# A change to a kernel

A Trainium2 kernel in Tile. Each change is traced through the code before it is run; then its result is given, and at the end why.

## The inputs

From the reference program:

~~~python
D_MODEL = 1024
BATCH = 1
SEQ = 512
DEPTH = 1
CTX_LEN = 256
GRID_W = 64
S5_WIDTH = D_MODEL // 4
S5_CH_PER_GROUP = 16
S5_GROUPS = S5_WIDTH // S5_CH_PER_GROUP
S5_STATE = 64
CONV_HEAD_DIM = 64
CONV_WIDTH = D_MODEL - S5_WIDTH
CONV_HEADS = CONV_WIDTH // CONV_HEAD_DIM
CONV_ROW_WIDTH = CONV_WIDTH // 2
CONV_TAPS = 3
D_MIX = S5_WIDTH + CONV_WIDTH
D_IN_PROJ = S5_WIDTH + 3 * CONV_WIDTH
N_EXPERT_GROUPS = 4
EXPERTS_PER_GROUP = 4
N_EXPERTS = N_EXPERT_GROUPS * EXPERTS_PER_GROUP
TOP_K_IN_GROUP = 2
D_EXPERT = D_MODEL // 2
N_MOD = 6
RMS_EPS = 1e-6
DT_MIN = 1e-3
DT_MAX = 1e-1
kernel_name = 'hybrid_s5_shortconv_hmoe_prefix_dit'
~~~

The reference program's inputs, by name, type and shape:

~~~text
x: float32 [1, 512, 1024]
c: float32 [1, 1024]
ctx: float32 [1, 256, 1024]
c_ctx: float32 [1024]
w_mod: float32 [1, 1024, 6144]
b_mod: float32 [1, 6144]
norm1_g: float32 [1, 1024]
norm2_g: float32 [1, 1024]
w_in: float32 [1, 1024, 2560]
s5_lambda_re: float32 [1, 2, 16, 64]
s5_lambda_im: float32 [1, 2, 16, 64]
s5_log_dt: float32 [1, 2, 16]
s5_b_re: float32 [1, 2, 16, 64, 16]
s5_b_im: float32 [1, 2, 16, 64, 16]
s5_c_re: float32 [1, 2, 16, 16, 64]
s5_c_im: float32 [1, 2, 16, 16, 64]
s5_d: float32 [1, 256]
w_glu: float32 [1, 256, 256]
b_glu: float32 [1, 256]
conv_w: float32 [1, 3, 768]
w_out: float32 [1, 1024, 1024]
router_group_w: float32 [1, 1024, 4]
router_group_b: float32 [1, 4]
router_expert_w: float32 [1, 1024, 16]
router_expert_b: float32 [1, 16]
expert_w1: float32 [1, 16, 1024, 512]
expert_w3: float32 [1, 16, 1024, 512]
expert_w2: float32 [1, 16, 512, 1024]
final_g: float32 [1024]
~~~

## The kernel

This version passes the check below. Parts that the changes do not touch are left out, as marked.

~~~python
from contextlib import ExitStack
import concourse.bass as bass
import concourse.tile as tile
from concourse import mybir
from concourse._compat import with_exitstack
F32 = mybir.dt.float32
F32R = mybir.dt.float32r
BF = mybir.dt.bfloat16
I32 = mybir.dt.int32
AF = mybir.ActivationFunctionType
OP = mybir.AluOpType
KB = 256
CAP = 96
@with_exitstack
def layer_kernel(
    ctx_: ExitStack, tc, x, c, ctx, c_ctx, w_mod, b_mod, norm1_g, norm2_g, w_in, s5_lambda_re,
    s5_lambda_im, s5_log_dt, s5_b_re, s5_b_im, s5_c_re, s5_c_im, s5_d, w_glu, b_glu, conv_w, w_out,
    router_group_w, router_group_b, router_expert_w, router_expert_b, expert_w1, expert_w3,
    expert_w2, final_g, out, dbg=None,
):
    nc = tc.nc
    V, S, P, T, D = nc.vector, nc.scalar, nc.gpsimd, nc.tensor, nc.sync
    X_AXIS = mybir.AxisListType.X
    def dump(name, ap):
        if dbg is not None and name in dbg:
            D.dma_start(dbg[name], ap)
# ... lines 27 to 29 left out
    def dap(t, off, dims):
        return bass.AP(tensor=t.tensor, offset=t.offset + off, ap=dims)
# ... lines 32 to 35 left out
    psp = ctx_.enter_context(tc.tile_pool(name="psp", bufs=1, space=bass.MemoryType.PSUM))
    drp = ctx_.enter_context(tc.tile_pool(name="drp", bufs=1, space=bass.MemoryType.DRAM))
    made = {}
    def at(kb, shape, part=128, dt=F32):
        n = 1
        for q in shape:
            n *= q
        off = int(round(kb * 1024))
        assert off + 4 * n <= AR_KB * 1024, (kb, shape)
        key = (off, n, dt)
        if key not in made:
            made[key] = nc.alloc_sbuf_tensor_at(f"b{off}_{n}_{len(made)}", [128, n], dt, offset=base + off).ap()
        a = made[key][0:part]
        if len(shape) == 1:
            return a
        names = "abcdef"[:len(shape)]
        kw = {names[i]: shape[i] for i in range(1, len(shape))}
        return a.rearrange(f"p ({' '.join(names)}) -> p {' '.join(names)}", **kw)
    def atr(kb, shape, part=128):
        return at(kb, shape, part, F32R)
    def f32(a):
        return a.bitcast(F32)
    def split(x_, hi, lo, e=None):
        S.activation(hi, x_, AF.Copy)
        return (e or V).tensor_sub(lo, x_, f32(hi))
    bank = [psp.tile([128, 512], F32, name=f"bank{i}") for i in range(8)]
# ... lines 62 to 64 left out
    def nb(g="w"):
        b = bank[groups[g][bctr[g] % len(groups[g])]]
        bctr[g] += 1
        return b
    def ct(shape, dt, name):
        return cst.tile(shape, dt, name=name)
    def mm(o, l, r, start, stop):
        T.matmul(o, l, r, start=start, stop=stop)
    def mm3(o, xh, xl, wh, wl, start, stop, w_first=False):
        for n, (a, b) in enumerate(((xh, wh), (xl, wh), (xh, wl))):
            l, r = (b, a) if w_first else (a, b)
            T.matmul(o, l, r, start=start and n == 0, stop=stop and n == 2)
# ... lines 77 to 80 left out
    R_F = R_MIN = R_SBD = 16
    R_HC, R_FC, R_H = 32, 40, 48
    R_CA, R_T, R_W, R_V, R_U, R_TMP = 64, 82, 90, 102, 114, 124
    R_CONV, R_SM = 133, 138
    R_YT = R_MINT = 147
    R_RING, R_HI, R_MOD, R_ODD = 163, 175, 187, 195
    vec = at(R_ODD, [128], part=16)
    vec2 = at(R_ODD + 0.5, [128], part=44)
    XC = [at(R_X + 4 * i, [1024]) for i in range(4)] + [at(R_HC + 4 * i, [1024]) for i in range(2)]
    wm_slot = [at(R_RING + 4 * i, [2, 512]) for i in range(8)]
    R2 = at(R_ODD + 1, [128], part=32)
    LD = ct([128, 2, 8], F32, "LD")
    Bt = at(R_SM, [2, 2, 8, 16])
    Braw, Craw, Crr = (at(q, [2, 2048], part=16) for q in (R_MINT, R_CA, R_F))
    def x_rows(o, i):
        for j in range(2):
            D.dma_start(o[j * 64:(j + 1) * 64], dap(x, (2 * i + j) * 1024, [[8192, 64], [1, 1024]]))
    def load_mod(q):
        D.dma_start(wm_slot[q % 8], dap(w_mod, q % 8 * 128 * 6144 + q // 8 * 512, [[6144, 128], [1024, 2], [1, 512]]))
    def load_x(i):
        x_rows(XC[i], i)
    def load_c(i):
        for j in range(4):
            D.dma_start(XC[4 + i][j * 32:(j + 1) * 32], dap(ctx, (4 * i + j) * 1024, [[8192, 32], [1, 1024]]))
    S.dma_start(vec[0:8], dap(c, 0, [[128, 8], [1, 128]]))
    S.dma_start(vec[8:16], dap(c_ctx, 0, [[128, 8], [1, 128]]))
# ... lines 107 to 112 stand in the diff
            r0 = (ri * 2 + d) * 8
            S.dma_start(R2[r0:r0 + 8].rearrange("r (a p) -> r a p", a=2), dap(src, d * 1024, [[64, 8], [512, 2], [1, 64]]))
    for g in range(2):
        S.dma_start(LD[g * 64:(g + 1) * 64], dap(s5_log_dt, g * 8, [[0, 64], [16, 2], [1, 8]]))
# ... lines 117 to 123 stand in the diff
    hi_u = [atr(72 + 4 * i, [8, 128]) for i in range(2)]
    def w_load(t, off):
# ... lines 126 to 133 stand in the diff
    load_x(1)
    load_mod(4)
    load_mod(5)
    load_x(2)
    load_x(3)
    load_mod(6)
# ... lines 140 to 145 stand in the diff
    V.tensor_scalar(tri, jp, 0.0, None, op0=OP.is_gt)
    ones_b = ct([128, 128], BF, "ones_b")
    V.memset(ones_b, 1.0)
    ones_f = ct([128, 128], F32, "ones_f")
    V.memset(ones_f, 1.0)
    dcol = ct([32, 8], F32, "dcol")
    for g in range(2):
        P.dma_start(dcol[g * 16:(g + 1) * 16], dap(s5_d, g * 128, [[1, 16], [16, 8]]))
    def tr(o, i, n=None):
        n = i.partition_size() if n is None else n
        T.transpose(o, i, ident[0:n, 0:n])
# ... lines 157 to 162 left out
        V.tensor_scalar(o.bitcast(I32), v[0].bitcast(I32), 1, None, op0=OP.logical_shift_right)
# ... lines 164 to 174 left out
    sc = ct([128, 16], F32, "sc")
    S.activation(sc, b[:, 0:16], AF.Silu)
    S.dma_start(vec2[0:16], dap(b_mod, 0, [[128, 16], [1, 128]]))
    S.dma_start(vec2[16:24], dap(norm1_g, 0, [[128, 8], [1, 128]]))
# ... lines 179 to 191 stand in the diff
    def group(k):
        return slice(k % 4 * 32, k % 4 * 32 + 32)
    mb = [None, None]
    def mod_pair(half, kp):
        if kp == 0:
            mb[:] = [nb("v"), nb("v")]
        for s in range(2):
            for k in (2 * kp, 2 * kp + 1):
                mm(mb[s][group(k)], scp[:, k], wm_slot[k][:, s], k < 4, k >= 4)
# ... lines 201 to 203 left out
    def mod_rows_out(half):
        V.tensor_copy(mrow[:, half, 0], mb[0])
        S.activation(mrow[:, half, 1], mb[1], AF.Copy)
    def mod_columns(half):
        b = nb("v")
        for s in range(2):
            for m4 in range(4):
                mm(b[:, (s * 4 + m4) * 2:(s * 4 + m4) * 2 + 2], mrow[:, half, s, m4 * 128:(m4 + 1) * 128], sel, True, True)
        hs = slice(half * 4, half * 4 + 4)
        for s in range(2):
            V.tensor_add(modT[:, s * 8 + half * 4:s * 8 + half * 4 + 4],
                         b[:, s * 8:s * 8 + 8].rearrange("p (m s) -> p m s", s=2),
                         vT[:, 16 + s * 8 + half * 4:20 + s * 8 + half * 4, None].to_broadcast([128, 4, 2]))
        V.scalar_tensor_tensor(Asc[:, hs], modT[:, 8 + half * 4:12 + half * 4], 1.0,
                               vT[:, 32 + half * 4:36 + half * 4, None].to_broadcast([128, 4, 2]),
# ... lines 219 to 224 left out
        V.tensor_scalar(n, xc, 1.4426950408889634, MAGIC, op0=OP.mult, op1=OP.add)
# ... lines 226 to 229 left out
        V.tensor_scalar(q, r, cs[6], None, op0=OP.mult)
        for k in range(5, -1, -1):
            V.scalar_tensor_tensor(q, q, cs[k], r, op0=OP.add, op1=OP.mult)
        V.tensor_scalar(n, n, 127.0, 0.0, op0=OP.add, op1=OP.max)
        V.tensor_scalar(xc.bitcast(I32), n, 8388608.0, None, op0=OP.mult)
        V.scalar_tensor_tensor(o, q, 1.0, xc, op0=OP.add, op1=OP.mult)
    def vsincos(so, co, th, t):
        k, r, r2, ps_, pc_, q = t
        V.tensor_scalar(k, th, 0.6366197723675814, MAGIC, op0=OP.mult, op1=OP.add)
# ... lines 239 to 244 left out
        V.scalar_tensor_tensor(ps_, ps_, 0.0, r2, op0=OP.add, op1=OP.mult)
        V.scalar_tensor_tensor(ps_, ps_, -1.6666654611e-1, r2, op0=OP.add, op1=OP.mult)
        V.scalar_tensor_tensor(ps_, ps_, 1.0, r, op0=OP.add, op1=OP.mult)
        yield
        V.tensor_scalar(pc_, r2, 2.443315711809948e-5, -1.388731625493765e-3, op0=OP.mult, op1=OP.add)
        V.scalar_tensor_tensor(pc_, pc_, 0.0, r2, op0=OP.add, op1=OP.mult)
        V.scalar_tensor_tensor(pc_, pc_, 4.166664568298827e-2, r2, op0=OP.add, op1=OP.mult)
        V.scalar_tensor_tensor(pc_, pc_, -0.5, r2, op0=OP.add, op1=OP.mult)
        V.tensor_scalar(pc_, pc_, 1.0, None, op0=OP.add)
        V.tensor_scalar(q, k, 0.25, -0.375, op0=OP.mult, op1=OP.add)
        V.tensor_scalar(q, q, MAGIC, None, op0=OP.add)
        V.tensor_scalar(q, q, -MAGIC, None, op0=OP.add)
        V.scalar_tensor_tensor(q, q, -4.0, k, op0=OP.mult, op1=OP.add)
        V.tensor_scalar(r, q, 1.0, None, op0=OP.is_equal)
        V.scalar_tensor_tensor(r2, q, 3.0, r, op0=OP.is_equal, op1=OP.add)
# ... lines 260 to 263 left out
        V.tensor_scalar(k, q, 2.0, None, op0=OP.is_ge)
        V.tensor_scalar(k, k, -2.0, 1.0, op0=OP.mult, op1=OP.add)
        V.tensor_mul(so, so, k)
        V.scalar_tensor_tensor(k, q, 2.0, r, op0=OP.is_equal, op1=OP.add)
# ... lines 268 to 296 left out
        for ri in range(2):
# ... lines 298 to 301 left out
        for ri in range(2):
# ... lines 303 to 305 left out
        for ri in range(2):
# ... lines 307 to 373 left out
    def s5_input(d):
        mt1 = at(R_V, [8, 8, 16])
        mt2 = at(R_V + 4, [8, 8, 16])
        sl = slice(7, None, -1) if d == 0 else slice(0, 8)
# ... lines 378 to 383 left out
        for ri in range(2):
# ... lines 385 to 401 left out
    def s5_output(d):
        ct1 = at(R_TMP, [4, 9, 16])
        ct2 = at(R_TMP + 2.25, [4, 9, 16])
        for q in range(2):
# ... lines 406 to 408 left out
            sl = slice(None, None, -1) if d else slice(0, 9)
# ... lines 410 to 432 left out
    def s5_inside_mm(d):
        for g4 in range(2):
# ... lines 435 to 444 left out
            else:
                S.activation(Kt[:, gq, 0:7], bv[:, :, 0:7], AF.Copy)
# ... lines 447 to 455 left out
    def run(g, n):
        for _ in range(n):
            if next(g, 0) == 0:
                return
# ... lines 460 to 465 left out
        S.activation(junk, XC[i], AF.Square, accum_out=ssq[:, i:i + 1])
    def roots(i0, n):
        rsqrt(rsx[:, i0:i0 + n], ssq[:, i0:i0 + n], rtx[:, 0:4 * n])
    def scaled_rows(i):
        S.activation(XC[i], XC[i], AF.Copy, scale=rsx[:, i:i + 1])
    Fall = at(R_F, [8, 512])
    F = [Fall[:, k].rearrange("p (a b) -> p a b", a=8) for k in range(8)]
    L = [atr(R_L + 2 * k, [8, 64]) for k in range(8)]
    H = [atr(R_H + 2 * k, [8, 64]) for k in range(8)]
    FC = [at(R_FC + k, [8, 32]) for k in range(8)]
    LC = [atr(R_FC + k, [8, 32]) for k in range(8)]
    HC = [atr(R_HC + k, [8, 32]) for k in range(8)]
    def turned_rows(i):
        for g in range(2):
# ... lines 480 to 483 left out
            if g == 0:
                S.activation(o_, i_, AF.Copy)
            else:
                V.tensor_copy(o_, i_)
    def modulated_input(k):
        S.activation(H[k], F[k], AF.Identity, scale=Asc[:, k, 0:1], bias=modT[:, k, 0:1])
        V.tensor_scalar(F[k], F[k], Asc[:, k, 0:1], modT[:, k, 0:1], op0=OP.mult, op1=OP.add)
        V.tensor_sub(L[k], F[k], f32(H[k]))
    small_ = s5_small()
    s5_turn_lam()
    run(small_, 1)
# ... lines 495 to 497 left out
    run(small_, 1)
# ... lines 499 to 505 left out
    run(small_, 1)
# ... lines 507 to 517 left out
    run(small_, 1)
# ... lines 519 to 528 left out
    run(small_, 1)
# ... lines 530 to 533 left out
    mod_pair(1, 3)
    mod_rows_out(1)
    for n in range(2):
        split(raw_u[n], hi_u[n], low_u[n])
# ... lines 538 to 558 stand in the diff
    ud = drp.tile([256, 768], F32, name="ud")
    ul, uc = [bank[5], bank[6]], bank[4]
# ... lines 561 to 567 stand in the diff
    for i in range(4, 6):
        scaled_rows(i)
    block_split(0)
    for k in range(8):
        for n in range(2):
            mm3(ul[n].rearrange("p (j c) -> p j c", j=8), H[k], L[k], hi_u[n][:, k], low_u[n][:, k], k == 0, k == 7, True)
    for k2 in range(4):
        b = nb("a")
        for k in range(2):
            for i in range(2):
                tr(b[:, k * 256 + i * 128:k * 256 + (i + 1) * 128], XC[4 + i][:, (2 * k2 + k) * 128:(2 * k2 + k + 1) * 128])
        for k in range(2):
            q = 2 * k2 + k
            S.activation(flat(FC[q]), b[:, k * 256:(k + 1) * 256], AF.Identity, scale=Asc[:, q, 1:2], bias=modT[:, q, 1:2])
    for n in range(2):
        S.activation(uT[:, n, :, 32:96], ul[n].rearrange("p (j c) -> p j c", j=8), AF.Copy)
    for q in range(8):
        split(FC[q], HC[q], LC[q])
    def u_context():
        for n in range(2):
            for k in range(8):
                mm3(uc[:, n * 256:(n + 1) * 256].rearrange("p (j c) -> p j c", j=8), HC[k], LC[k],
                    hi_u[n][:, k], low_u[n][:, k], k == 0, k == 7, True)
        for n in range(2):
            S.activation(uT[:, n, :, 0:32], uc[:, n * 256:(n + 1) * 256].rearrange("p (j c) -> p j c", j=8), AF.Copy)
            P.dma_start(ud[n * 128:(n + 1) * 128, :], uT[:, n].rearrange("p a b -> p (a b)"))
        for j in range(8):
            P.dma_start(U[j * 16:(j + 1) * 16, :, 64:160], dap(ud, j * 96, [[768, 16], [768 * 16, 16], [1, 96]]))
    YPOS = [0, 1, 7, 6, 5, 4, 3, 2]
    Y = [at(R_YT + 2 * YPOS[k], [512]) for k in range(8)]
    z3 = lambda q: q.rearrange("p (j c) -> p j c", j=8)
    ext = [at(R_CONV + 2.5 * i, [10, 64]) for i in range(2)]
    for i in range(2):
        P.memset(ext[i], 0.0)
    zb = {}
# ... lines 603 to 609 stand in the diff
        e, o, bo = ext[n % 2], z3(Y[2 + n]), z3(zb[i])
        w3 = [vT[:, 42 + tp * 6 + n:43 + tp * 6 + n] for tp in range(3)]
        if nm == "c":
            S.activation(e[:, 1:9], bo, AF.Copy)
        if nm == "v":
            V.tensor_mul(e[:, 1:9], e[:, 1:9], bo)
            S.activation(o, e[:, 1:9], AF.Copy, scale=w3[1])
            if n < 3:
                r8v = lambda a: a.rearrange("p (r c) -> p r c", c=8)
                S.activation(r8v(e[:, 0])[:, :, 1:8], r8v(e[:, 8])[:, :, 0:7], AF.Copy)
                S.activation(r8v(e[:, 9])[:, :, 0:7], r8v(e[:, 1])[:, :, 1:8], AF.Copy)
# ... lines 621 to 633 left out
    def s5_drive(h):
        if h == 0:
            S.activation(U[:, :, 0:64], U[:, :, 96:160], AF.Copy)
        for gp in range(4 * h, 4 * h + 4):
            b = nb("s")
            for d in range(2):
                for ri in range(2):
                    for g in range(2):
                        gg = g * 8 + gp
                        rhs = U[:, gg, 64:160] if d == 0 else U[:, gg, 0:96]
                        o = (d * 2 + ri) * 96
                        mm(b[g * 64:(g + 1) * 64, o:o + 96], Min[:, d, ri, gp, g * 64:(g + 1) * 64], rhs, True, True)
            bv = b[:, 0:384].rearrange("p (d r c) -> p d r c", d=2, r=2)
            S.activation(Vv[:, 0, :, gp], bv[:, 0], AF.Copy)
            S.activation(Vv[:, 1, :, gp], bv[:, 1, :, ::-1], AF.Copy)
        if h == 1:
            P.memset(Sbd, 0.0)
    def s5_scan(d):
# ... lines 652 to 662 left out
        S.activation(T2, r8[:, d * 8:d * 8 + 8, None].to_broadcast([128, 8, 96]), AF.Copy)
# ... lines 664 to 666 left out
        V.tensor_tensor_scan(f2(vR), f2(T2), f2(T1), 0.0, op0=OP.mult, op1=OP.add)
        yield 2.1
        V.tensor_tensor_scan(f2(vI), f2(T2), f2(T3), 0.0, op0=OP.mult, op1=OP.add)
# ... lines 670 to 672 left out
        sl = slice(0, 64) if d == 0 else slice(63, None, -1)
# ... lines 674 to 676 left out
        for g in range(2):
            ps_ = slice(g * 64, g * 64 + 64)
            V.tensor_sub(Sbd[ps_, d, 0, :, g * 64:g * 64 + 64], o1[ps_, :, sl], o2[ps_, :, sl])
# ... lines 680 to 683 left out
        for g in range(2):
            ps_ = slice(g * 64, g * 64 + 64)
            V.scalar_tensor_tensor(Sbd[ps_, d, 1, :, g * 64:g * 64 + 64], o1[ps_, :, sl], -1.0,
                                   o2[ps_, :, sl], op0=OP.mult, op1=OP.subtract)
# ... lines 688 to 691 left out
    def s5_rows(g4):
        b = nb("s")
        for g in range(4):
            gp = g4 * 4 + g
            o = b[:, g * 128:(g + 1) * 128]
            for d in range(2):
                for ri in range(2):
                    mm(o, Sbd[:, d, ri, gp], CA[:, d, ri, gp, 1 - d:9 - d].rearrange("p a b -> p (a b)"),
                       d == 0 and ri == 0, False)
            for gg in range(2):
                mm(b[gg * 64:(gg + 1) * 64, g * 128:(g + 1) * 128], U[:, gg * 8 + gp, 96:160],
                   Tz[:, gg * 8 + gp], False, True)
        S.activation(ys[:, g4 * 4:g4 * 4 + 4].rearrange("p g h -> p (g h)"), b, AF.Copy)
# ... lines 705 to 714 left out
    def s5_gelu_turned():
        for j4 in range(2):
# ... lines 717 to 719 left out
            S.activation(gT[:, :, j4 * 4:j4 * 4 + 4, :], b.rearrange("p (j a c) -> p a j c", j=4, a=2), AF.Copy)
    def s5_glu():
        for mo in range(2):
            b = nb("s")
            for ki in range(2):
                mm(b, wg[:, ki, mo * 128:(mo + 1) * 128], gT[:, ki].rearrange("p j c -> p (j c)"), ki == 0, ki == 1)
            S.activation(sg[:, mo], b, AF.Sigmoid, bias=vT[:, 40 + mo:41 + mo])
            V.tensor_mul(Y[mo], gT[:, mo].rearrange("p j c -> p (j c)"), sg[:, mo])
    accp = [at(32 + 4 * q, [1024]) for q in range(4)]
    acc = [accp[q // 2][:, q % 2 * 512:q % 2 * 512 + 512] for q in range(8)]
# ... lines 730 to 763 stand in the diff
    tab = drp.tile([6 * CAP * 16, 4], I32, name="tab")
    colF = ct([128, 4], F32, "colF")
    P.iota(colF, pattern=[[128, 4]], base=0, channel_multiplier=1, allow_small_or_imprecise_dtypes=True)
    eI = ct([128, 16], F32, "eI")
    P.iota(eI, pattern=[[1, 16]], base=0, channel_multiplier=0, allow_small_or_imprecise_dtypes=True)
    dec = ct([128, 4], F32, "dec")
    P.iota(dec, pattern=[[-1, 4]], base=4, channel_multiplier=0, allow_small_or_imprecise_dtypes=True)
    slotI = ct([128, CAP], F32, "slotI")
    P.iota(slotI, pattern=[[1, CAP]], base=0, channel_multiplier=0, allow_small_or_imprecise_dtypes=True)
    dumpF = ct([128, 1], F32, "dumpF")
    P.iota(dumpF, pattern=[[0, 1]], base=512, channel_multiplier=1, allow_small_or_imprecise_dtypes=True)
# ... lines 775 to 780 stand in the diff
    wr = ct([128, 8, 20], F32, "wr")
    wr_g = at(197, [2, 16])
    wr_e = at(197.25, [2, 64])
    P.dma_start(wr_g, dap(router_group_w, 0, [[16, 128], [2048, 2], [1, 16]]))
    P.dma_start(wr_e, dap(router_expert_w, 0, [[64, 128], [8192, 2], [1, 64]]))
    V.tensor_copy(wr[:, :, 0:4], wr_g.rearrange("p h (j n) -> p (h j) n", j=4))
    V.tensor_copy(wr[:, :, 4:20], wr_e.rearrange("p h (j n) -> p (h j) n", j=4))
    def chunk(q):
        return slice(q // 4 * 512 + q % 4, q // 4 * 512 + 512, 4)
    rb = ct([128, 20], F32, "rb")
    P.dma_start(rb[:, 0:4], dap(router_group_b, 0, [[0, 128], [1, 4]]))
    P.dma_start(rb[:, 4:20], dap(router_expert_b, 0, [[0, 128], [1, 16]]))
# ... lines 793 to 796 left out
    w13 = [[(src[0, e, k2 // 2 * 512:(k2 // 2 + 1) * 512].rearrange("(p j) f -> p j f", j=4)
             [:, k2 % 2 * 2:k2 % 2 * 2 + 2], [2, 512]) for src in (expert_w1, expert_w3) for k2 in range(4)] for e in range(16)] + [[]]
# ... lines 799 to 811 left out
    def load_to(n):
        while n_load[0] <= min(n, len(pieces) - 1):
            src, sh = pieces[n_load[0]]
            d = D.dma_start(at(ring[n_load[0] % len(ring)], sh), src)
# ... lines 816 to 820 left out
    def split_to(n):
        while n_split[0] <= min(n, len(pieces) - 1):
# ... lines 823 to 825 left out
            split(at(r, sh), atr(hps[m % len(hps)], sh), atr(r, sh))
            n_split[0] += 1
    XR = [at(80 + 4 * i, [1024]) for i in range(4)]
    XA = [at(48 + 4 * i, [1024]) for i in range(4)]
# ... lines 830 to 836 stand in the diff
    order = [2, 3, 4, 5, 6, 7, 0, 1]
    todo = [(h, k) for h in range(2) for k in order]
    psb = [[bank[4 + i] for i in range(4)], [bank[i] for i in range(4)]]
    lgb = bank[6]
    def wo_load(n):
        if n < 16:
            h, k = todo[n]
            D.dma_start(wor[n % NWO], w_out[0, k * 128:(k + 1) * 128, h * 512:(h + 1) * 512])
    def wo_parts(n):
# ... lines 846 to 851 left out
        split(wor[i], woh[i], wol[i])
        if h == 0:
            split(Y[k], YH[k], YL[k])
    def wo_mm(n):
        h, k = todo[n]
        i = n % NWO
        for q in range(4):
            l = slice(q * 128, q * 128 + 128)
            mm3(psb[h][q], YH[k][:, l], YL[k][:, l], woh[i], wol[i], n % 8 == 0, n % 8 == 7)
        wo_load(n + NWO)
    AST = ct([128, 2, 8], F32, "AST")
    crow = ct([128, 20], F32, "crow")
    wrA = ct([128, 8, 20], F32, "wrA")
    def columns_of_rows():
        rowp = (accp[2], accp[1])
        b = bank[3]
        for j in range(2):
            for k in range(8):
                tr(b[:, j * 8 + k:j * 8 + k + 1], rowp[j][0:1, chunk(k)])
        V.tensor_copy(AST.rearrange("p a b -> p (a b)"), b[:, 0:16])
        V.tensor_mul(wrA, wr, AST[:, 0, :, None].to_broadcast([128, 8, 20]))
        for k in range(8):
            mm(b[:, 32:52], AST[:, 1, k:k + 1].to_broadcast([128, 128]), wr[:, k], k == 0, k == 7)
        V.tensor_add(crow, b[:, 32:52], rb)
# ... lines 876 to 885 left out
    def spend(us):
        while us > 0:
            c_ = next(beside, None)
            if c_ is None:
# ... lines 890 to 895 left out
    def task(ready):
        if tasks and (tasks[0][0] is None or tasks[0][0] in ready):
            tasks.pop(0)[1]()
    mods_ = mod_rows()
    block_mm(0)
    run(small_, 9)
    block_split(1)
# ... lines 903 to 914 stand in the diff
        spend((5.0, 3.0, 4.5)[(i - 1) % 3])
        if i == 15:
            P.dma_start(wg, dap(w_glu, 0, [[256, 128], [256 * 128, 2], [1, 256]]))
# ... lines 918 to 924 left out
    run(mods_, 99)
# ... lines 926 to 930 left out
    for i in range(4):
        x_rows(XR[i], i)
    zt = at(187, [1024])
    zb = zt.bitcast(BF)
    P.memset(zt, 0.0)
    P.dma_start(yd[512:640, :], zt)
    P.dma_start(td[512:640, :], zt)
    for n in range(8):
# ... lines 939 to 952 stand in the diff
    RM = ct([128, 4, 16], F32, "RM")
    G12 = ct([128, 4, 2], F32, "G12")
    ss2 = ct([128, 2, 4], F32, "ss2")
    rs = ct([128, 4], F32, "rs")
    rst = ct([128, 16], F32, "rst")
    tTs = [at(187 + 2 * i, [4, 128]) for i in range(4)]
    junk2 = at(144, [256]).bitcast(BF)
    def add_x(i, h):
        r = slice(h * 512, h * 512 + 512)
        if h == 0:
            t = at(102 + 2 * (i % 2), [512])
            V.tensor_mul(t, psb[h][i], mx2[h])
            V.tensor_add(XR[i][:, r], t, XR[i][:, r])
        else:
            V.tensor_add(XR[i][:, r], psb[h][i], XR[i][:, r])
    def x_squares(i, h):
        S.activation(junk2, XR[i][:, h * 512:h * 512 + 512], AF.Square, accum_out=ss2[:, h, i:i + 1])
    def x_turned(i, h):
        r = slice(h * 512, h * 512 + 512)
        b = bank[(4, 5, 7)[i % 3] if h == 0 or i < 3 else 0]
        for k in range(4):
            tr(b[:, k * 128:(k + 1) * 128], XR[i][:, chunk(h * 4 + k)])
        if h == 0:
            x_squares(i, h)
        D.dma_start(yd[i * 128:(i + 1) * 128, r], XR[i][:, r])
        if h == 0 or i % 2:
            S.activation(flat(tTs[i]), b, AF.Copy)
        else:
            V.tensor_copy(flat(tTs[i]), b)
    def logits(i, h):
# ... lines 983 to 990 stand in the diff
    wo_parts(11)
    T.matmul(lgb, zb[:, 0:128], zb[:, 0:512], start=True, stop=False, skip_group_check=True)
    x_turned(0, 0)
# ... lines 994 to 1005 left out
        add_x(i, 1)
        x_squares(i, 1)
    for i in range(4):
# ... lines 1009 to 1021 stand in the diff
    def top(val, oh, mx, w):
        sh = list(val.shape)
        bc = lambda q: q[:, :, :, None].to_broadcast(sh)
        V.reduce_max(mx, val, axis=X_AXIS)
        V.tensor_tensor(oh, val, bc(mx), op=OP.is_equal)
        V.tensor_mul(oh, oh, dec[:, None, None, :].to_broadcast(sh))
        V.reduce_max(w, oh, axis=X_AXIS)
        V.tensor_tensor(oh, oh, bc(w), op=OP.is_equal)
# ... lines 1030 to 1040 left out
    for k, oh in enumerate((oh1, oh2)):
        V.tensor_mul(OF[:, :, k], oh, ohg[:, :, :, None].to_broadcast([128, 4, 4, 4]))
    of = OF.rearrange("p i k g e -> p i k (g e)")
    V.tensor_add(Mb, of[:, :, 0], of[:, :, 1])
    b = bank[7]
    mm(b[:, 0:64], tri, Mb.rearrange("p i e -> p (i e)"), True, False)
    for q in range(3):
        for i in range(q + 1, 4):
            mm(b[:, i * 16:i * 16 + 16], ones_b, Mb[:, q], False, q == 2)
    V.tensor_scalar(RM, Mb, -4096.0, 4096.0, op0=OP.mult, op1=OP.add)
    V.tensor_add(RM, RM, b[:, 0:64].rearrange("p (i e) -> p i e", i=4))
    X0 = [bank[0], bank[1]]
# ... lines 1053 to 1063 stand in the diff
    XHs, XLs = [96, 102], [99, 105]
    sil, hh, hT_h, hT_l = 32, 34, 144, 145.5
    def gather(e):
# ... lines 1067 to 1073 stand in the diff
        P.indirect_dma_start(out=yd[:, :], out_offset=bass.IndirectOffsetOnAxis(ap=ix, axis=0),
                             in_=src, in_offset=None, bounds_check=639, oob_is_err=True, compute_op=OP.add)
    st = {}
    def columns(e, h):
        if e > 15:
            return
        xg = at(XG, [1024], part=CAP)
        b = st["x", e, h] = nb()
        for k in range(4):
            q = h * 4 + k
            tr(b[:, k * CAP:(k + 1) * CAP], xg[:, chunk(q)])
    def parts(e, h):
        if e > 15:
            return
        z = st["x", e, h][:, 0:4 * CAP].rearrange("p (a b) -> p a b", a=4)
        split(z, atr(XHs[e % 2], [8, CAP])[:, h * 4:h * 4 + 4], atr(XLs[e % 2], [8, CAP])[:, h * 4:h * 4 + 4])
# ... lines 1090 to 1100 stand in the diff
    def gates(part):
        if part == 0:
            V.tensor_sub(pe, gl, gm.to_broadcast([128, 4, 4]))
            S.activation(pe, pe, AF.Exp)
            V.reduce_sum(gs1, pe, axis=X_AXIS)
# ... lines 1106 to 1108 left out
            V.reduce_sum(dm, w4, axis=X_AXIS)
# ... lines 1110 to 1112 left out
        V.tensor_scalar(g1, dm, 1.0, None, op0=OP.add)
        V.reciprocal(g1, g1)
        V.tensor_mul(g1, g1, gp_)
        V.tensor_mul(g2_, g1, dm)
# ... lines 1117 to 1150 stand in the diff
            mm(b[:, 0:16], ones_b, Mb[:, q], q == 0, q == 3)
        cntF = ct([128, 17], F32, "cntF")
        V.tensor_copy(cntF[:, 0:16], b[:, 0:16])
        V.reduce_max(cntF[:, 16:17], cntF[:, 0:16], axis=X_AXIS)
# ... lines 1155 to 1159 left out
    def piece(q=0):
        n = n_used[0] + q
        sh = pieces[n][1]
        return atr(hps[n % len(hps)], sh), atr(ring[n % len(ring)], sh)
    def up_(e, w, k2):
        if e > 15:
            return
        if k2 == 0:
            st["h", e, w] = nb()
        b = st["h", e, w]
        XH, XL = atr(XHs[e % 2], [8, CAP]), atr(XLs[e % 2], [8, CAP])
        wh, wl = piece()
        for kk in range(2):
            k = 2 * k2 + kk
            mm3(b[0:CAP], XH[:, k], XL[:, k], wh[:, kk], wl[:, kk], k == 0, k == 7)
    def gated(e):
        S.activation(at(sil, [512], part=CAP), st["h", e, 0][0:CAP], AF.Silu)
    def hidden(e):
        s_, h_ = at(sil, [512], part=CAP), at(hh, [512], part=CAP)
        V.tensor_mul(h_, s_, st["h", e, 1][0:CAP])
    def ht(e):
        p = (hT_h, hT_l) if e < 15 else (XHs[0], XHs[0] + 1.5)
        return [atr(q, [4, CAP]) for q in p]
    def hidden_t(e):
        h_ = at(hh, [512], part=CAP)
# ... lines 1185 to 1187 left out
        split(b[:, 0:4 * CAP].rearrange("p (a b) -> p a b", a=4), *ht(e))
    def down(e, k, hs=(0, 1)):
# ... lines 1190 to 1194 left out
        for h in hs:
            r = slice(h * 512, h * 512 + 512)
            mm3(yb[h][0:CAP], hH[:, k], hL[:, k], wh[:, r], wl[:, r], k == 0, k == 3)
    def rows(e, hs=(0, 1)):
# ... lines 1199 to 1201 left out
        yt = at(YO if e < 15 else XG, [1024], part=CAP)
        for h in hs:
            r = slice(h * 512, h * 512 + 512)
# ... lines 1205 to 1218 stand in the diff
    yH, yl = atr(fr[5], [1024], part=CAP), atr(fr[6], [1024], part=CAP)
    yf = [at(fr[8 + q], [1024]) for q in range(4)]
    ss3 = ct([128, 2, 4], F32, "ss3")
# ... lines 1222 to 1226 left out
    def final_loads():
        for i in range(4):
            D.dma_start(yL_[i], yd[i * 128:(i + 1) * 128, :])
    def final_parts(h):
        yt, r = at(XG, [1024], part=CAP), half[h]
        S.activation(yH[:, r], yt[:, r], AF.Copy)
        V.tensor_sub(yl[:, r], yt[:, r], f32(yH[:, r]))
    def placed(h):
        for i in range(4):
            b = st["f", i, h] = nb()
            mm(b, oT[:, i], yH[:, half[h]], True, False)
            mm(b, oT[:, i], yl[:, half[h]], False, (i, h) not in by_pe)
    by_pe = ((3, 0), (3, 1))
    def added(i, h):
        if (i, h) in by_pe:
            mm(st["f", i, h], ident, yL_[i][:, half[h]], False, True)
# ... lines 1243 to 1247 left out
        S.activation(at(fr[7], [512]), total(i, h), AF.Square, accum_out=ss3[:, h, i:i + 1])
    def by_g(i, h):
        P.tensor_mul(yf[i][:, half[h]], yL_[i][:, half[h]], fg[:, half[h]])
    def rooted(q):
        c = slice(2 * q, 2 * q + 2)
        V.tensor_add(ss3[:, 0, c], ss3[:, 0, c], ss3[:, 1, c])
        S.activation(rs3[:, c], ss3[:, 0, c], AF.Sqrt, scale=4.0 / 1024, bias=eps4)
# ... lines 1255 to 1261 left out
        V.scalar_tensor_tensor(o, a, 3.0, o, op0=OP.add, op1=OP.mult)
    def store(i, y, r):
        for j in range(2):
            D.dma_start(dap(out, (2 * i + j) * 1024 + r.start, [[8192, 64], [1, r.stop - r.start]]), y[j * 64:(j + 1) * 64, r])
    def done(i, h, e):
        r, c = half[h], slice(i, i + 1)
        if e is V:
            V.scalar_tensor_tensor(yf[i][:, r], total(i, h), rs3[:, c], fg[:, r], op0=OP.mult, op1=OP.mult)
        elif e is D:
            V.tensor_scalar(yf[i][:, r], yf[i][:, r], rs3[:, c], None, op0=OP.mult)
        elif e is S:
            S.activation(yf[i][:, r], yf[i][:, r], AF.Copy, scale=rs3[:, c])
# ... lines 1274 to 1277 left out
    oT = atr(195, [4, 128], part=CAP)
    if True:
        split_to(AHEAD - 1)
        up_(0, 0, 0)
        used()
# ... lines 1283 to 1289 stand in the diff
        up_(0, 0, 3)
        used()
        up_(0, 1, 0)
# ... lines 1293 to 1304 left out
        gather(2)
# ... lines 1306 to 1321 left out
        for e in range(1, 14):
            if e == 8:
                for i in range(4):
                    V.tensor_scalar(OH0[i], slotI, RM[:, i, 15:16], None, op0=OP.is_equal)
# ... lines 1326 to 1329 left out
            gather(e + 2)
# ... lines 1331 to 1358 left out
            if e == 8:
                b = nb()
                for i in range(4):
                    tr(b[0:CAP, i * 128:(i + 1) * 128], OH0[i])
                S.activation(oT.rearrange("p a b -> p (a b)"), b[0:CAP], AF.Copy)
# ... lines 1364 to 1367 left out
        gather(16)
# ... lines 1369 to 1429 left out
        for _ in range(9):
# ... lines 1431 to 1460 left out
    with tc.If(nmax > CAP):
        add_rows(at(XG, [1024], part=CAP), idx[:, 15:16])
# ... lines 1463 to 1480 left out
        with tc.For_i(0, 16, 1) as e:
            ne = nc.values_load(cntI[0:1, bass.ds(e, 1)], min_val=0, max_val=512)
            with tc.If(ne > CAP):
                with tc.For_i(1, 6, 1) as q:
# ... lines 1485 to 1487 left out
                    xg = at(XG, [1024], part=CAP)
# ... lines 1489 to 1504 left out
                    s_, h_ = at(sil, [512], part=CAP), at(hh, [512], part=CAP)
# ... lines 1506 to 1560 left out
~~~

## The check

Each version is built for the chip and then run in the instruction-level simulator with its race detector on. The run must end, and the outputs must be finite and agree with the reference within bounds. A version can fail by a data race, a semaphore race, a deadlock, NaN or inf, wrong values, a read of memory that it has not written, or a refusal by the build. The simulator fills memory that was never written with NaN and refuses most reads of bytes that still belong to an earlier tile. Tile gives a tile its slot at its first write; tiles of one tag take their slots in the order in which the code first writes them, while other ready work may be reordered; a deadlock over slots is found when the kernel is built. The race detector takes semaphore waits and drains, with what follows from them, as order. Queue order serves between TensorE's matmuls and transposes, except in the row-tile case below; on another engine it does not order a compute instruction's write after an earlier compute instruction's read, whatever the distance. It also counts as data races, when nothing orders them, two engines on one PSUM bank and 32-partition quadrant, reads included; two matmuls from different row tiles of one tiling mode into one bank and quadrant; and two Pool instructions in which different Q7 cores both read or both write the same 16 partitions, the cores being counted from each operand's start partition. A wait on an engine's compute instruction covers its earlier compute instructions. Most reads of SBUF or PSUM bytes last written under another tensor's name are refused, padding included.

## Change 1, to the kernel above

~~~diff
--- before.py
+++ after.py
@@ -107,6 +107,8 @@
     warm = ct([1, 1], F32, "warm")
     wsrc = ct([1, 1], F32, "wsrc")
     P.memset(wsrc, 1.0)
+    scp = at(R_CONV, [8, 32])
+    P.memset(scp, 0.0)
     S.activation(warm, wsrc, AF.Silu)
     for ri, src in enumerate((s5_lambda_re, s5_lambda_im)):
         for d in range(2):
@@ -117,7 +119,7 @@
     def load_bc(dst, srcs):
         for ri, src in enumerate(srcs):
             for d in range(2):
-                D.dma_start(dst[d * 8:(d + 1) * 8, ri].rearrange("q (a e) -> q a e", a=2),
+                P.dma_start(dst[d * 8:(d + 1) * 8, ri].rearrange("q (a e) -> q a e", a=2),
                             dap(src, d * 16384, [[1024, 8], [8192, 2], [1, 1024]]))
     raw_u = [at(64 + 4 * i, [8, 128]) for i in range(2)]
     low_u = [atr(64 + 4 * i, [8, 128]) for i in range(2)]
@@ -126,8 +128,6 @@
         D.dma_start(t, dap(w_in, off, [[2560, 128], [2560 * 128, 8], [1, 128]]))
     load_mod(0)
     load_mod(1)
-    load_bc(Braw, (s5_b_re, s5_b_im))
-    load_bc(Craw, (s5_c_re, s5_c_im))
     load_mod(2)
     load_mod(3)
     load_x(0)
@@ -140,6 +140,8 @@
     load_mod(7)
     jp = at(R_U, [128], dt=I32)
     P.iota(jp, pattern=[[1, 128]], base=0, channel_multiplier=-1)
+    load_bc(Braw, (s5_b_re, s5_b_im))
+    load_bc(Craw, (s5_c_re, s5_c_im))
     ident = ct([128, 128], F32, "ident")
     V.tensor_scalar(ident, jp, 0.0, None, op0=OP.is_equal)
     tri = ct([128, 128], BF, "tri")
@@ -179,13 +181,13 @@
     S.dma_start(vec2[24:26], dap(b_glu, 0, [[128, 2], [1, 128]]))
     S.dma_start(vec2[26:44], dap(conv_w, 0, [[128, 18], [1, 128]]))
     vT = ct([128, 64], F32, "vT")
-    scp = at(R_CONV, [8, 32])
-    P.memset(scp, 0.0)
     V.tensor_copy(scp[:, :, 0:2], sc.rearrange("p (s k) -> p k s", s=2))
     sel = ct([128, 2], F32, "sel")
     V.tensor_add(sel, ident[:, 0:2], ident[:, 32:34])
     V.tensor_add(sel, sel, ident[:, 64:66])
     V.tensor_add(sel, sel, ident[:, 96:98])
+    selb = ct([98, 1], F32, "selb")
+    V.tensor_add(selb, sel[0:98, 0:1], ident[0:98, 97:98])
     mrow = at(R_T, [2, 2, 512])
     modT = ct([128, 16, 2], F32, "modT")
     Asc = ct([128, 8, 2], F32, "Asc")
@@ -538,21 +540,20 @@
     mod_columns(1)
     raw = [at(R_RING + 4 * i, [8, 128]) for i in range(3)]
     low = [atr(R_RING + 4 * i, [8, 128]) for i in range(3)]
-    hi = [atr(R_HI + 4 * i, [8, 128]) for i in range(3)]
+    hi = [atr(R_HI + 4 * i, [8, 128]) for i in range(2)]
     blocks = [(nm, n, off + n * 128) for n in range(6) for nm, off in (("c", 1024), ("v", 1792), ("b", 256))]
     def block_load(i):
         if i < 18:
             w_load(raw[i % 3], blocks[i][2])
     def block_split(i):
         if i < 18:
-            split(raw[i % 3], hi[i % 3], low[i % 3])
-    mslot = [at(R_MOD + 4 * i, [2, 512]) for i in range(2)]
-    def row_loads(u):
-        if u < 16:
-            q, k4 = u // 2, u % 2
-            for k2 in range(2):
-                D.dma_start(mslot[k2], dap(w_mod, (4 * k4 + 2 * k2) * 128 * 6144 + 2048 + q * 512,
-                                           [[6144, 128], [6144 * 128, 2], [1, 512]]))
+            split(raw[i % 3], hi[i % 2], low[i % 3])
+    mslot = [at(q, [2, 512]) for q in (R_MOD, R_MOD + 4, R_HI + 8)]
+    def row_load(n, to=None, e=D):
+        if n < 24 or to is not None:
+            q, k2 = n // 4, n % 4
+            e.dma_start(mslot[n % 3] if to is None else to,
+                        dap(w_mod, 2 * k2 * 128 * 6144 + 2048 + q * 512, [[6144, 128], [6144 * 128, 2], [1, 512]]))
     for i in range(3):
         block_load(i)
     uT = at(R_U, [2, 8, 96])
@@ -561,7 +562,8 @@
     U = at(R_U, [16, 160])
     for k in range(4, 8):
         modulated_input(k)
-    row_loads(0)
+    for n in range(3):
+        row_load(n)
     for i in range(4, 6):
         squares(i)
     roots(4, 2)
@@ -603,7 +605,7 @@
     def block_mm(i):
         b = zb[i] = nb("c")
         for k in range(8):
-            mm3(z3(b), H[k], L[k], hi[i % 3][:, k], low[i % 3][:, k], k == 0, k == 7, True)
+            mm3(z3(b), H[k], L[k], hi[i % 2][:, k], low[i % 3][:, k], k == 0, k == 7, True)
         block_load(i + 3)
     def block_out(i):
         nm, n, _ = blocks[i]
@@ -730,34 +732,36 @@
     mx2, sh2, A2, mx5 = (acc[2 * i:2 * i + 2] for i in range(4))
     g2 = at(195, [512])
     rowb = [None]
-    def row_unit(u):
+    def row_unit(u, slots=None):
         q, k4 = u // 2, u % 2
         if k4 == 0:
             rowb[0] = nb("m")
-            mm(rowb[0][0:32], ones_f[0:1, 0:32], acc[q][0:1], True, False)
-        for k in range(4 * k4, 4 * k4 + 4):
-            mm(rowb[0][group(k)], sc[:, k:k + 1].to_broadcast([128, 32]), mslot[k // 2 % 2][:, k % 2], 0 < k < 4, k >= 4)
-        row_loads(u + 1)
+        for k2 in range(2):
+            sl = mslot[(2 * u + k2) % 3] if slots is None else slots[k2]
+            for k in (4 * k4 + 2 * k2, 4 * k4 + 2 * k2 + 1):
+                mm(rowb[0][group(k)], sc[:, k:k + 1].to_broadcast([128, 32]), sl[:, k % 2], k < 4, k >= 4)
+            if slots is None:
+                row_load(2 * u + k2 + 3)
     def row_sum(q):
-        S.activation(acc[q], rowb[0], AF.Copy)
+        S.activation(acc[q][0:97], rowb[0][0:97], AF.Copy)
         if q // 2 == 2:
             P.dma_start(g2, dap(norm2_g, (q % 2) * 512, [[0, 128], [1, 512]]))
     def row_wide(q):
         b = nb("m")
-        mm(b, sel[:, 0:1].to_broadcast([128, 128]), acc[q], True, True)
+        mm(b, selb.to_broadcast([98, 128]), acc[q][0:98], True, True)
         if q // 2 == 2:
             V.scalar_tensor_tensor(acc[q], b, 1.0, g2, op0=OP.add, op1=OP.mult)
         else:
             S.activation(acc[q], b, AF.Copy)
     def mod_rows():
-        for u in range(16):
+        for u in range(12):
             if u % 2 == 0 and u:
                 row_wide(u // 2 - 1)
             row_unit(u)
             if u % 2:
                 row_sum(u // 2)
             yield
-        row_wide(7)
+        row_wide(5)
         yield
     td = drp.tile([640, 1024], F32, name="td")
     yd = drp.tile([640, 1024], F32, name="yd")
@@ -775,6 +779,7 @@
     tileF = ct([128, 4, 2], F32, "tileF")
     P.iota(tileF, pattern=[[1, 4], [0, 2]], base=0, channel_multiplier=0, allow_small_or_imprecise_dtypes=True)
     Dt = ct([128, 4, 2, 6], BF, "Dt")
+    Dg = ct([128, 4, 2, 3], BF, "Dg")
     P.memset(Dt, 1.0)
     V.tensor_copy(Dt[:, :, :, 1], colF[:, 0:1, None].to_broadcast([128, 4, 2]))
     V.tensor_copy(Dt[:, :, :, 2], tileF)
@@ -830,7 +835,7 @@
     YL = [atr(R_YT + 2 * YPOS[k], [512]) for k in range(8)]
     YH = [atr(48 + 2 * k, [512]) for k in range(8)]
     NWO = 6
-    wo_at = [163, 175, 167, 179, 171, 183]
+    wo_at = [163, 183, 167, 175, 171, 179]
     wor = [at(q, [512]) for q in wo_at]
     wol = [atr(q, [512]) for q in wo_at]
     woh = [atr(q + 2, [512]) for q in wo_at]
@@ -903,12 +908,13 @@
     spend(2.0)
     u_context()
     for q in range(4):
-        D.dma_start(accp[q][0:1, :], dap(b_mod, 2048 + q * 1024, [[1024, 1], [1, 1024]]))
+        D.dma_start(accp[q][97:98, :], dap(b_mod, 2048 + q * 1024, [[1024, 1], [1, 1024]]))
     for i in range(1, 18):
         ready = set(done)
         block_split(i + 1)
         block_mm(i)
-        run(mods_, 1)
+        if i != 2:
+            run(mods_, 1)
         block_out(i - 1)
         if len(tasks) > 4:
             task(ready)
@@ -939,14 +945,14 @@
         if n:
             wo_parts(n + 2)
         wo_mm(n)
+        if n == 0:
+            columns_of_rows()
         if n < 3:
             task(done)
         if n == 1:
             load_to(3)
         if n == 3:
             load_to(11)
-        if n == 4:
-            columns_of_rows()
     assert not tasks
     Mb = ct([128, 4, 16], BF, "Mb")
     OF = ct([128, 4, 2, 4, 4], F32, "OF")
@@ -983,8 +989,14 @@
         for k in range(4):
             T.matmul(lgb[:, i * 32:i * 32 + 20], tTs[i][:, k], wrA[:, h * 4 + k], start=False, stop=h == 1 and k == 3,
                      skip_group_check=True)
+    late = [[at(q, [2, 512]) for q in (108, 112)], [at(q, [2, 512]) for q in (136, 140)]]
+    def late_load(u, e):
+        for k2 in range(2):
+            row_load(2 * u + k2, late[u % 2][k2], e)
     add_x(0, 0)
     add_x(1, 0)
+    late_load(12, D)
+    late_load(13, D)
     wo_parts(10)
     wo_mm(8)
     add_x(2, 0)
@@ -1009,13 +1021,24 @@
         x_turned(i, 1)
     for i in range(4):
         logits(i, 1)
-    for i in range(4):
-        P.tensor_mul(XA[i], XR[i], accp[2])
     load_to(19)
-    for _ in range(40):
-        mm(bank[3][:, 0:256], ones_b, ones_f.bitcast(BF), True, True)
+    for u in (12, 13):
+        row_unit(u, late[u % 2])
+        late_load(u + 2, P)
+    row_sum(6)
+    row_wide(6)
+    def busy(n):
+        for _ in range(n):
+            mm(bank[3], ones_b, ones_f.bitcast(BF)[:, None, 0:256].to_broadcast([128, 2, 256]), True, True)
+    busy(4)
     V.tensor_add(ss2[:, 0], ss2[:, 0], ss2[:, 1])
     rsqrt(rs, ss2[:, 0], rst)
+    rsp = ct([128, 4], F32, "rsp")
+    P.tensor_copy(rsp, rs)
+    for q in range(3):
+        P.tensor_copy(Dt[:, :, :, 3 + q], rsp[:, :, None].to_broadcast([128, 4, 2]))
+        if q < 2:
+            P.tensor_sub(rsp, rsp, Dt[:, :, 0, 3 + q])
     lg = ct([128, 4, 20], F32, "lg")
     V.tensor_mul(lg, lgb[:, 0:128].rearrange("p (i n) -> p i n", i=4)[:, :, 0:20], rs[:, :, None].to_broadcast([128, 4, 20]))
     V.tensor_add(lg, lg, crow[:, None, :].to_broadcast([128, 4, 20]))
@@ -1053,11 +1076,6 @@
     gate = ct([CAP, 16], F32, "gate")
     idx = ct([CAP, 16], I32, "idx")
     OH0 = [ct([128, CAP], F32, f"OH0{i}") for i in range(4)]
-    for i in range(4):
-        V.tensor_scalar(OH0[i], slotI, RM[:, i, 0:1], rs[:, i:i + 1], op0=OP.is_equal, op1=OP.mult)
-    for k in range(8):
-        for i in range(4):
-            mm(X0[k // 4][:, k % 4 * CAP:(k % 4 + 1) * CAP], XR[i][:, chunk(k)], OH0[i], i == 0, i == 3)
     groups["w"] = [2, 3, 6, 7, 4, 5, 0, 1]
     bctr["w"] = 0
     XG, YO = 187, 36
@@ -1067,7 +1085,7 @@
         if e > 15:
             return
         xg = at(XG, [1024], part=CAP)
-        return P.indirect_dma_start(out=xg, out_offset=None, in_=td[:, :],
+        return P.indirect_dma_start(out=xg, out_offset=None, in_=(td if e else yd)[:, :],
                              in_offset=bass.IndirectOffsetOnAxis(ap=idx[:, e:e + 1], axis=0),
                              bounds_check=639, oob_is_err=True)
     def add_rows(src, ix):
@@ -1090,11 +1108,9 @@
     def first_parts(h):
         z = at(XLs[0], [8, CAP])[:, h * 4:h * 4 + 4]
         for k in range(3, -1, -1):
-            b = X0[h][:, k * CAP:(k + 1) * CAP]
-            if h == 0:
-                S.activation(z[:, k], b, AF.Identity, scale=AST[:, 0, k:k + 1], bias=AST[:, 1, k:k + 1])
-            else:
-                V.tensor_scalar(z[:, k], b, AST[:, 0, 4 + k:5 + k], AST[:, 1, 4 + k:5 + k], op0=OP.mult, op1=OP.add)
+            q = 4 * h + k
+            S.activation(z[:, k], X0[h][:, k * CAP:(k + 1) * CAP], AF.Identity, scale=AST[:, 0, q:q + 1],
+                         bias=AST[:, 1, q:q + 1])
         split(z, atr(XHs[0], [8, CAP])[:, h * 4:h * 4 + 4], atr(XLs[0], [8, CAP])[:, h * 4:h * 4 + 4])
     n_used = [0]
     cntI = ct([128, 17], I32, "cntI")
@@ -1117,34 +1133,17 @@
         G = ct([128, 4, 2], F32, "G")
         V.tensor_copy(G, G12)
         for q in range(3):
-            V.tensor_copy(Dt[:, :, :, 3 + q], G)
+            V.tensor_copy(Dg[:, :, :, q], G)
             if q < 2:
-                V.tensor_sub(G, G, Dt[:, :, :, 3 + q])
-    def tables():
-        rk = ct([128, 4, 2], F32, "rk")
-        em = at(195, [4, 2, 16])
-        V.tensor_mul(em, of, RM[:, :, None, :].to_broadcast([128, 4, 2, 16]))
-        V.reduce_sum(rk, em, axis=X_AXIS)
-        Aoh = at(195, [4 * CAP]).bitcast(BF).rearrange("p (j s) -> p j s", j=8)
-        Boh = at(32, [384]).bitcast(BF).rearrange("p (j e f) -> p j e f", j=8, e=16)
-        V.tensor_tensor(Aoh, slotI[:, None, :].to_broadcast([128, 8, CAP]),
-                        rk.rearrange("p i k -> p (i k)")[:, :, None].to_broadcast([128, 8, CAP]), op=OP.is_equal)
-        V.tensor_tensor(Boh, OF.rearrange("p i k g e -> p (i k) (g e)")[:, :, :, None].to_broadcast([128, 8, 16, 6]),
-                        Dt.rearrange("p i k f -> p (i k) f")[:, :, None, :].to_broadcast([128, 8, 16, 6]), op=OP.mult)
-        return Aoh, Boh
-    def slots(Aoh, Boh):
-        slot_b = bank[5][0:CAP, 0:96]
+                V.tensor_sub(G, G, Dg[:, :, :, q])
+    def slots(D_, n, o):
+        b = at(o, [8 * 16 * n // 2]).bitcast(BF).rearrange("p (j e f) -> p j e f", j=8, e=16)
+        V.tensor_tensor(b, OF.rearrange("p i k g e -> p (i k) (g e)")[:, :, :, None].to_broadcast([128, 8, 16, n]),
+                        D_.rearrange("p i k f -> p (i k) f")[:, :, None, :].to_broadcast([128, 8, 16, n]), op=OP.mult)
+        s_ = bank[5][0:CAP, 0:16 * n]
         for j in range(8):
-            mm(slot_b, Aoh[:, j], Boh[:, j].rearrange("p e f -> p (e f)"), j == 0, j == 7)
-        sl3 = slot_b.rearrange("p (e f) -> p e f", f=6)
-        slt = at(196.5, [16, 6], part=CAP)
-        V.tensor_copy(slt, sl3)
-        V.tensor_add(gate, slt[:, :, 3], slt[:, :, 4])
-        V.tensor_add(gate, gate, slt[:, :, 5])
-        idf = ct([CAP, 16], F32, "idf")
-        V.scalar_tensor_tensor(idf, slt[:, :, 2], 128.0, slt[:, :, 1], op0=OP.mult, op1=OP.add)
-        V.tensor_scalar(slt[:, :, 0], slt[:, :, 0], dumpF[0:CAP], dumpF[0:CAP], op0=OP.mult, op1=OP.subtract)
-        V.tensor_sub(idx, idf, slt[:, :, 0])
+            mm(s_, Aoh[:, j], b[:, j].rearrange("p e f -> p (e f)"), j == 0, j == 7)
+        return s_.rearrange("p (e f) -> p e f", f=n)
     def counts():
         b = bank[4]
         for q in range(4):
@@ -1205,14 +1204,47 @@
             V.scalar_tensor_tensor(yt[:, r], yb[h][0:CAP], gate[:, e:e + 1], mx5[h][0:CAP], op0=OP.mult, op1=OP.mult)
         if e < 15:
             add_rows(yt, idx[:, e:e + 1])
-    for i in range(4):
-        V.scalar_tensor_tensor(XA[i], XA[i], rs[:, i:i + 1], accp[1], op0=OP.mult, op1=OP.add)
+    rk = ct([128, 4, 2], F32, "rk")
+    em = at(195, [4, 2, 16])
+    V.tensor_mul(em, of, RM[:, :, None, :].to_broadcast([128, 4, 2, 16]))
+    V.reduce_sum(rk, em, axis=X_AXIS)
+    Aoh = at(195, [4 * CAP]).bitcast(BF).rearrange("p (j s) -> p j s", j=8)
+    V.tensor_tensor(Aoh, slotI[:, None, :].to_broadcast([128, 8, CAP]),
+                    rk.rearrange("p i k -> p (i k)")[:, :, None].to_broadcast([128, 8, CAP]), op=OP.is_equal)
+    busy(8)
+    sl3 = slots(Dt, 6, 32)
+    slt = ct([CAP, 16, 6], F32, "slt")
+    V.tensor_copy(slt, sl3)
+    idf = ct([CAP, 16], F32, "idf")
+    V.scalar_tensor_tensor(idf, slt[:, :, 2], 128.0, slt[:, :, 1], op0=OP.mult, op1=OP.add)
+    V.tensor_scalar(slt[:, :, 0], slt[:, :, 0], dumpF[0:CAP], dumpF[0:CAP], op0=OP.mult, op1=OP.subtract)
+    V.tensor_sub(idx, idf, slt[:, :, 0])
+    gather(0)
+    rs0 = ct([CAP, 1], F32, "rs0")
+    dg = at(34, [CAP], part=CAP)
+    V.tensor_add(rs0, slt[:, 0, 3:4], slt[:, 0, 4:5])
+    V.tensor_add(rs0, rs0, slt[:, 0, 5:6])
+    V.tensor_scalar(dg, ident[0:CAP, 0:CAP], rs0, None, op0=OP.mult)
+    for u in (14, 15):
+        row_unit(u, late[u % 2])
+    row_sum(7)
+    row_wide(7)
+    busy(4)
+    def token(i):
+        V.scalar_tensor_tensor(XA[i], XR[i], rs[:, i:i + 1], accp[2], op0=OP.mult, op1=OP.mult)
+        V.tensor_add(XA[i], XA[i], accp[1])
         D.dma_start(td[i * 128:(i + 1) * 128, :], XA[i])
+    token(0)
+    token(1)
+    token(2)
+    xg = at(XG, [1024], part=CAP)
+    for q in range(8):
+        mm(X0[q // 4][:, q % 4 * CAP:(q % 4 + 1) * CAP], xg[:, chunk(q)], dg, True, True)
     first_parts(0)
+    first_parts(1)
+    token(3)
     gates(0)
-    first_parts(1)
     gates(1)
-    ab = tables()
     fr = [ring[(len(pieces) + q) % len(ring)] for q in range(12)]
     yL_ = [at(fr[q], [1024]) for q in range(4)]
     fg = at(fr[4], [1024])
@@ -1283,7 +1315,10 @@
         up_(0, 0, 1)
         used()
         up_(0, 0, 2)
-        slots(*ab)
+        gt = slots(Dg, 3, 32)
+        V.tensor_copy(slt[:, :, 0:3], gt)
+        V.tensor_add(gate, slt[:, :, 0], slt[:, :, 1])
+        V.tensor_add(gate, gate, slt[:, :, 2])
         gather(1)
         counts()
         used()
~~~

### Trace

1. The diff in order.
- `scp` memset moves up: 133 to 134 KB.
- `load_bc` moves from the sync to the Pool queue, after `jp`.
- `selb` [98,1] is new.
- `hi` shrinks to two slots (175, 179). `mslot` becomes three (187, 191, 183), with `row_load(n)`.
- `row_unit` drops the bias matmul. The bias goes to partition 97, read through `selb`.
- `mod_rows` makes 12 units. Tile `Dg` is new, and `wo_at` is reordered.
- The `b_mod` DMA goes to row 97, trip i=2 skips `mods_`, and `columns_of_rows` moves to n=0.
- `late` slots at 108, 112, 136, 140 serve units 12 to 15. `busy` writes bank 3.
- `rsp` is split into `Dt`. The `OH0` matmuls go.
- `gather(0)` reads `yd`. `first_parts` uses ScalarE only.
- `slots` is rewritten. The tables move earlier, `token` replaces the XA code, `dg` and `rs0` are new, and gates go through `Dg`.

2. `scp`. The Pool memset fills 133..134 and `V.tensor_copy(scp[:, :, 0:2], sc...)` follows. Printed early buffers include `jp` at 114, `Braw` 147..163, `Craw` 64..80, `Crr` 16..32 and `wm_slot` 163..195. None covers 133. `R_X` is in left-out lines, so its placement cannot be confirmed. Both writes and later reads use the same cached name.

3. `load_bc` on the Pool queue. There is no cast and no transpose, so either generator is legal. The Trainium skill's DMA page says the completion semaphore is what orders a dependent access, and Tile generates that wait for `Braw` and `Craw` readers. Does `raw_u` (64..72) collide with `Craw`? Its loads are not in the printed block 126 to 142. They are in left-out lines, and nothing printed puts them before the Craw load.

4. Row loads by hand. `row_load(n)` takes q=n//4, k2=n%4, so its first chunk is k=2*k2. `row_unit(0)`: slots 0 and 1 hold n=0, 1, with k 0..3; it then loads n=3 and n=4 into slots 0 and 1. `row_unit(1)`: n=2 and n=3, slots 2 and 0, with k=4..7. `row_unit(11)`: n=22, 23, slots 1 and 2; further loads have n>=24 with no `to`, so nothing is issued. Each reload follows the matmuls that read its slot in program order.
Slot 2 at 183 has the same key as `wm_slot[5]`, whose last use, `mod_pair(1, 3)`, comes earlier. `hi` no longer reaches 183.

5. `hi` with two slots. Trip i splits block i+1 into `hi[(i+1)%2]`, then `block_mm(i)` reads `hi[i%2]`. At i=1: the split goes to slot 0 (block 0, already multiplied) and the read is slot 1. At i=16: the split goes to slot 1 and the read is slot 0. At i=17, `block_split(18)` does nothing. The pairs stay apart.

6. Does the sum still include the bias once? In `row_unit`, chunks k=0..3 each start their own quadrant and k=4..7 add and stop. A start clears the bits of a bank and quadrant only (the Trainium skill, PSUM page), so the four groups do not disturb each other. `row_sum` copies partitions 0..96 and leaves 97 alone, where the DMA put the bias. `sel` column 0 is one at 0, 32, 64 and 96; `selb` adds 97. `acc[q][0:98]` has every row written: 0..96 by ScalarE, 97 by DMA under the `accp` name. The sum is four partials plus bias.

7. `mods_` count: 12 units plus one final step are 13 yields. Trips 1 to 17 without i=2 give 16, and `run(mods_, 99)` follows anyway. So `accp[2]` and `accp[1]` are complete before `columns_of_rows` at n=0. It uses bank 3, while `psb[0]` is banks 4..7 and `psb[1]` first writes at n=8. The result is copied out inside the function. Tasks at n<3 come after it.

8. `wo_at`. Six 4 KB slots tile 163..187 with no overlap, now in another order. Slot 1 at 183 is `mslot[2]`; its last reader is unit 11, and a later DMA waits for it.

9. Late slots. 108..116 and 136..144 lie clear of `t` (102..106), `junk2` (144..145), `XR` (80..96), `Y` (147..163) and `XLs[1]` (up to 108). Of the old tenants, U ended with the tasks, asserted empty, and `ext` with the earlier `block_out` calls. `ring` and `hps` are left out; a clash there cannot be decided. Unit 12 uses `late[0]`, then n=28, 29 are loaded into it for unit 14; unit 13 and `late[1]` likewise.
The `m` banks are left out too. Units 12 and 13 run while `lgb` (bank 6) is unread, so bank 6 in that group would spoil the logits. No printed line says so.

10. `busy`: `ones_f.bitcast(BF)` has 256 columns, broadcast to [2,256], 512 elements into bank 3 of 512 fp32. That is one bank. The output is 2-D and the moving operand 3-D, with equal element counts; whether the builder compares shapes is not printed. The moving step-0 dimension is an ordinary pattern. The result is never read, and the bf16 halves are 0 and 1, finite.

11. `rsp` on the Pool: SBUF operands only, all starting at partition 0, so core shares agree. `Dt[..., 3..5]` get the three bf16 parts of `rs` after the memset of `Dt`. The part subtracted from `rsp` is the one stored.

12. First slot table. `b` at 32 takes 384 floats, 32..33.5, and 768 bf16 is 8x96. It overwrites `mx2`, whose printed use is in `add_x`, finished. `dg` at 34 takes 384 bytes, also inside `accp[0]`. `Aoh` occupies 195..196.5 and must last until `slots(Dg, 3, 32)`; `g2` at 195 is written only for q 4 and 5, and `tTs` ends at 195. `slt` is now its own tile. Occupied slot: column 0 is 1, so `1*dump-dump`=0 and idx is the token. Empty slot: 0-dump is subtracted, giving 512+p, at most 607, within bounds.

13. `gather(0)` reads `yd`. Rows 0..511 were written by `x_turned` for both halves, rows 512..639 zeroed. The scatter-adds come later, so the values are XR. The destination 187..191 overlaps `tTs`, read by logits already. The product `xg[:, chunk].T @ dg` is [128,96] with each column scaled by its token's rs; `AST` then gives scale and bias. An empty slot gives the bias alone, and its gate is 0. X0 holds 4*96=384 columns in a bank.

14. `token`: XR*rs*A2 then +sh2, matching the removed pair of operations. All four are written to `td` before `gather(1)`. `accp[1]` is overwritten by `YO` at 36 only in `rows(0)`. `row_wide(7)` completes `mx5` before rows as well.

15. Gates: `Dg` is filled in `gates`, and `slots(Dg, 3, 32)` uses 192 floats at 32 before `gated(0)` writes `sil`. `slt[:, :, 0:3]` is rewritten after `idf` and `idx` used it, and `rs0` has its own tile. Three parts add to the gate. `OH0` now gets its first write at e==8, before the transpose. The new tiles are a few hundred bytes.

16. Forecast: no printed line leads to a failure. The riskiest access is `gather(0)` from `yd`, closed by the earlier `x_turned` stores and the zeroed rows. What remains open includes the left-out `m` bank group, the ring addresses against the late slots, and the 2-D/3-D shapes in `busy`.

Verdict before the run: it passes the check (chance of passing: 72 in 100).

### Result

The version passed the check.

## Why change 1 passed

A near version read memory that it had not written, or went out of bounds:

~~~text
RuntimeError: Attempt to read data for sbuf tensor b201216_80_189_2426 (id: 254) accessed memory that's potentially conflicting with
  - b201216_96_194_2482 (line 47, id: 267)
~~~

From that version to this one:

~~~diff
--- before.py
+++ after.py
@@ -1214,5 +1214,5 @@
     busy(8)
     sl3 = slots(Dt, 6, 32)
-    slt = at(196.5, [16, 6], part=CAP)
+    slt = ct([CAP, 16, 6], F32, "slt")
     V.tensor_copy(slt, sl3)
     idf = ct([CAP, 16], F32, "idf")
~~~

It holds because the slot table no longer borrows arena bytes. The code's `at` keys each region by offset, size and dtype, so two sizes at one offset are two tensors over the same bytes. In the kernel before the change, `tables()` and `slots(*ab)` ran after `gates(0)` and `gates(1)`, so `slt = at(196.5, [16, 6], part=CAP)` was written late. The change moves the table ahead of the gates.

The near version kept `at(196.5, ...)`. Since 196.5 * 1024 = 201216 and 16 * 6 = 96, that is `b201216_96_194_2482`. The refused read is of `b201216_80_189_2426`, 80 elements at the same offset: 320 bytes, all inside the 384 of `slt`. Its creation and its reader are not printed; likely it is data that the gates still need. The check's rule, that most reads of bytes last written under another tensor's name are refused, decides the near version, and its message names the pair.

With `slt = ct([CAP, 16, 6], F32, "slt")` the table has its own tile, and the early `V.tensor_copy(slt, sl3)` spares those bytes. `Aoh` is 384 floats, 1536 bytes from 195 KB, and ends exactly at 201216. The chip was not run; there the near version would likely compute from overwritten values.

The trace in hindsight. The forecast was right, but the riskiest place was passed over. Step 12 says "`slt` is now its own tile" without asking what lives at 196.5 KB once the table runs before the gates; step 16 picks `gather(0)` instead.

Step 4 is false in "whose last use, `mod_pair(1, 3)`": with kp=3 that call reads `wm_slot[6]` and `wm_slot[7]`, while `wm_slot[5]` is read at kp=2. Step 1 goes too far in "`first_parts` uses ScalarE only": its scale and bias now run there, but the `split` it calls still ends in `V.tensor_sub`.

Steps 2, 3 and 9 rested in part on left-out lines. The pass settles for the simulator the open doubts on the `m` banks, the ring against the late slots, and the shapes in `busy`.

To carry over. When a change moves a write to a fixed-address scratch buffer ahead of other work, check which tensors made at the same offset with another size are still to be read by the work it now precedes.
